# A change to a kernel

A Trainium2 kernel in Tile. Each change is traced through the code before it is run; then its result is given, and at the end why.

## The inputs

From the reference program:

~~~python
D_MODEL = 2048
BATCH = 1
SEQ = 256
DEPTH = 2
N_MIXERS = 2
N_HEADS = 16
HEAD_DIM = D_MODEL // N_HEADS
ROT_DIM = HEAD_DIM // 4
ROPE_THETA = 500000.0
EPS = 1e-6
A_KV_HEADS = 4
IDX_HEADS = 16
IDX_DIM = 64
IDX_ROT_DIM = IDX_DIM // 4
IDX_TOPK_MAX = 256
A_QBLOCK = 128
A_IN = N_HEADS * HEAD_DIM + 2 * A_KV_HEADS * HEAD_DIM + IDX_HEADS * IDX_DIM + IDX_DIM + IDX_HEADS
MOBA_BLOCK = 256
MOBA_TOPK = 3
B_QBLOCK = 32
B_IN = 3 * N_HEADS * HEAD_DIM
D_FF = -(-8 * D_MODEL // (3 * 256)) * 256
N_A = (DEPTH + 1) // 2
N_B = DEPTH // 2
kernel_name = "hybrid_dsa_moba_sandwich_adaln"
_drawn_inputs = setup_inputs
def setup_inputs(seed: int = 0) -> dict:
    key = jax.random.key(seed)
    ks = jax.random.split(key, 13)
    f32 = jnp.float32
    hd = N_HEADS * HEAD_DIM
    x = jax.random.normal(ks[0], (BATCH, SEQ, D_MODEL), f32)
    c = jax.random.normal(ks[1], (BATCH, D_MODEL), f32)
    start = jax.random.randint(ks[2], (BATCH, 1), 0, 4096, dtype=jnp.int32)
    positions = start + jnp.arange(SEQ, dtype=jnp.int32)[None, :]
    a_w_in = jax.random.normal(ks[3], (N_A, D_MODEL, A_IN), f32) * D_MODEL ** -0.5
    a_w_o = jax.random.normal(ks[4], (N_A, hd, D_MODEL), f32) * hd ** -0.5
    b_w_in = jax.random.normal(ks[5], (N_B, D_MODEL, B_IN), f32) * D_MODEL ** -0.5
    b_w_o = jax.random.normal(ks[6], (N_B, hd, D_MODEL), f32) * hd ** -0.5
    ada_w = jax.random.normal(ks[7], (DEPTH, D_MODEL, 6 * D_MODEL), f32) * (0.5 * D_MODEL ** -0.5)
    ada_b = jax.random.normal(ks[8], (DEPTH, 6 * D_MODEL), f32) * 0.01
    norm_g = 1.0 + 0.02 * jax.random.normal(ks[9], (DEPTH, 4, D_MODEL), f32)
    ffn_w_in = jax.random.normal(ks[10], (DEPTH, D_MODEL, 2 * D_FF), f32) * D_MODEL ** -0.5
    ffn_w_out = jax.random.normal(ks[11], (DEPTH, D_FF, D_MODEL), f32) * D_FF ** -0.5
    return {"x": x, "c": c, "positions": positions,
            "a_w_in": a_w_in, "a_w_o": a_w_o, "b_w_in": b_w_in, "b_w_o": b_w_o,
            "ada_w": ada_w, "ada_b": ada_b, "norm_g": norm_g,
            "ffn_w_in": ffn_w_in, "ffn_w_out": ffn_w_out}
def setup_inputs(seed=0):
    import zlib
    import numpy as np
    out = dict(_drawn_inputs(seed))
    spreads = {}
    factors = {}
    for name, (base, spread) in spreads.items():
        noise = np.random.default_rng([zlib.crc32(name.encode()), seed]).standard_normal(out[name].shape)
        drawn = base * np.exp(spread * noise) if base else spread * noise
        out[name] = __import__('jax').numpy.asarray(drawn.astype(out[name].dtype))
    for name, factor in factors.items():
        out[name] = (out[name] * factor).astype(out[name].dtype)
    return out
~~~

## The kernel

This version passes the check below.

~~~python
from contextlib import ExitStack
import numpy as np
import concourse.bass as bass
import concourse.tile as tile
from concourse import mybir
F32 = mybir.dt.float32
F32R = mybir.dt.float32r
I32 = mybir.dt.int32
AF = mybir.ActivationFunctionType
ALU = mybir.AluOpType
AX = mybir.AxisListType
D = 2048
S = 256
P = 128
KT = D // P
DEPTH = 2
N_HEADS = 16
HD = 128
ROT = 32
KV = 4
IH = 16
ID = 64
IROT = 16
TOPK = 64
DFF = 5632
FT = DFF // P
CUTS = (0, 8, 15, 22)
EPS = 1e-6
APART = 4
THETA = 500000.0
QSCALE = float(HD ** -0.5)
ISCALE = float(IH ** -0.5 * ID ** -0.5)
NEG = -3.0e38
RS = 9.0 / 64.0
GONE = -3.4e38
TWO_PI_HI = 6.28125
TWO_PI_MID = float(np.float32(2 * np.pi - 6.28125).view(np.uint32).__and__(np.uint32(0xFFFFE000)).view(np.float32))
TWO_PI_LO = float(np.float32(2 * np.pi - 6.28125 - TWO_PI_MID))
INV_2PI = float(np.float32(1.0 / (2 * np.pi)))
ROUND_MAGIC = 12582912.0
PI_SAFE = 3.1415925
def trunk(ctx, tc, xT, xn, c, c_cols, pos, consts, mod_b, gains, ada, ada_rows, a_small, a_in, a_o, b_in, b_o, f_in, f_out, out):
    nc = tc.nc
    V, A, T, G = nc.vector, nc.scalar, nc.tensor, nc.gpsimd
    one = ctx.enter_context(tc.tile_pool(name="one", bufs=1))
    blk = ctx.enter_context(tc.tile_pool(name="blk", bufs=20))
    wp = ctx.enter_context(tc.tile_pool(name="wp", bufs=4))
    tmp = ctx.enter_context(tc.tile_pool(name="tmp", bufs=4))
    sm = ctx.enter_context(tc.tile_pool(name="sm", bufs=3))
    psum = ctx.enter_context(tc.tile_pool(name="psum", bufs=5, space=bass.MemoryType.PSUM))
    dram = ctx.enter_context(tc.tile_pool(name="dram", bufs=1, space=bass.MemoryType.DRAM))
    psum_a = ctx.enter_context(tc.tile_pool(name="psum_a", bufs=3, space=bass.MemoryType.PSUM))
    def big(dt=F32, shape=(P, 2, 512)):
        return blk.tile(list(shape), dt, tag="blk", name="blk")
    def t2(shape=(P, 2, 256), dt=F32):
        return tmp.tile(list(shape), dt, tag="t2", name="t2")
    def t1(w=S):
        return tmp.tile([P, w], F32, tag="t1", bufs=8, name="t1")
    def soft(shape):
        return tmp.tile(shape, F32, tag="soft", bufs=3, name="soft")
    def bank():
        return psum_a.tile([P, 512], F32, tag="bank", name="bank")
    def acc():
        return psum.tile([P, 512], F32, tag="acc", name="acc")
    c_b = one.tile([P, D], F32, name="c_b")
    c_row = wp.tile([P, D], F32, tag="ada", bufs=2, name="ada")
    nc.sync.dma_start(c_row[0:1, :], c)
    ones_m = one.tile([P, P], F32, name="ones_m")
    V.memset(ones_m, 1.0 / D)
    x_tile = one.tile([P, KT * S], F32, name="x")
    x = x_tile.rearrange("p (k s) -> p k s", k=KT)
    x_tok = x_tile.rearrange("p (t d) -> p t d", t=2)
    for j in range(0, KT, 4):
        nc.sync.dma_start(x[:, j:j + 4, :], xT[:, j:j + 4, :])
    for i in range(4):
        cb = acc()
        T.matmul(cb, ones_m[0:1, :], c_row[0:1, 512 * i:512 * i + 512], start=True, stop=True)
        A.activation(c_b[:, 512 * i:512 * i + 512], cb, AF.Silu, scale=float(D))
    modraw = one.tile([P, DEPTH * 6 * KT], F32, name="modraw")
    modlate = one.tile([P, 2 * KT], F32, name="modlate")
    def small_inputs():
        modb = one.tile([P, DEPTH * 6 * KT], F32, name="modb")
        nc.sync.dma_start(modb, mod_b)
        gain = one.tile([P, DEPTH * 4 * KT], F32, name="gain")
        nc.sync.dma_start(gain, gains)
        cst = one.tile([P, 4], F32, name="cst")
        nc.sync.dma_start(cst, consts)
        c_col = one.tile([P, KT], F32, name="c_col")
        nc.sync.dma_start(c_col, c_cols)
        A.activation(c_col, c_col, AF.Silu)
        return modb, gain, cst, c_col
    jp = t2((P, P))
    G.iota(jp, pattern=[[1, P]], base=0, channel_multiplier=-1, allow_small_or_imprecise_dtypes=True)
    ident = one.tile([P, P], F32, name="ident")
    V.tensor_scalar(ident, jp, 0.0, None, op0=ALU.is_equal)
    scaled_ident = one.tile([P, P], F32, name="scaled_ident")
    V.tensor_scalar(scaled_ident, ident, RS, None, op0=ALU.mult)
    tri1 = one.tile([P, S], F32, name="tri1")
    V.memset(tri1[:, :P], 0.0)
    tri = tri1[:, P:]
    V.tensor_scalar(tri, jp, 0.0, NEG, op0=ALU.is_gt, op1=ALU.mult)
    def rope_tables(col, cos_t, sin_t):
        posi = tmp.tile([P, S], I32, tag="t2", name="posi")
        nc.sync.dma_start(posi, pos.to_broadcast([P, S]))
        ang = t2((P, S))
        V.tensor_copy(ang, posi)
        V.tensor_scalar(ang, ang, cst[:, col:col + 1], None, op0=ALU.mult)
        n = t2((P, S))
        V.tensor_scalar(n, ang, INV_2PI, ROUND_MAGIC, op0=ALU.mult, op1=ALU.add)
        V.tensor_scalar(n, n, ROUND_MAGIC, None, op0=ALU.subtract)
        for part in (TWO_PI_HI, TWO_PI_MID, TWO_PI_LO):
            V.scalar_tensor_tensor(ang, n, -part, ang, op0=ALU.mult, op1=ALU.add)
        V.tensor_scalar(ang, ang, PI_SAFE, -PI_SAFE, op0=ALU.min, op1=ALU.max)
        A.activation(sin_t, ang, AF.Sin)
        A.activation(n, ang, AF.Sin, scale=0.5)
        V.tensor_mul(n, n, n)
        V.tensor_scalar(cos_t, n, -2.0, 1.0, op0=ALU.mult, op1=ALU.add)
        V.tensor_scalar(sin_t, sin_t, cst[:, col + 1:col + 2], None, op0=ALU.mult)
    def mod_col(layer, part, j):
        i = (layer * 6 + part) * KT + j
        return slice(i, i + 1)
    def ada_tile(layer, part, j):
        w = wp.tile([P, D], F32, tag="ada", bufs=2, name="ada")
        nc.sync.dma_start(w, ada[layer, part * KT + j])
        V.scalar_tensor_tensor(w, w, 1.0, c_b, op0=ALU.mult, op1=ALU.mult,
                               accum_out=modraw[:, mod_col(layer, part, j)])
    def ada_halves(part, j):
        for i, sums in enumerate((modraw, modlate)):
            w = big(F32, (P, D // 2))
            nc.sync.dma_start(w, ada[0, part * KT + j, :, i * (D // 2):(i + 1) * (D // 2)])
            V.scalar_tensor_tensor(w, w, 1.0, c_b[:, i * (D // 2):(i + 1) * (D // 2)], op0=ALU.mult, op1=ALU.mult,
                                   accum_out=sums[:, mod_col(0, part, j)])
    row_bank = []
    def ada_row_tile(layer, part, k):
        w = wp.tile([P, D], F32, tag="ada", bufs=2, name="ada")
        nc.sync.dma_start(w, ada_rows[k])
        if k == 0:
            row_bank.append(acc())
        b = row_bank[-1]
        for q in range(4):
            T.matmul(b[32 * q:32 * q + 32, :], c_col[:, k:k + 1].to_broadcast([P, 32]), w[:, 512 * q:512 * q + 512],
                     start=k == 0, stop=k == KT - 1, tile_position=(0, 32 * q))
        if k < KT - 1:
            return
        rows = t2((P, 512))
        A.activation(rows, b, AF.Copy)
        tb = bank()
        for i in range(4):
            T.transpose(tb[:, i * P:(i + 1) * P], rows[:, i * P:(i + 1) * P], ident)
        i = (layer * 6 + part) * KT
        V.tensor_copy(modraw[:, i:i + KT].rearrange("p (q i) -> p q i", q=4),
                      tb.rearrange("p (i q z) -> p q i z", i=4, q=4)[:, :, :, 0])
    class Pace:
        queue = []
        rate = 0.0
        due = 0.0
        ahead = False
    def ada_steps(n):
        for _ in range(min(n, len(Pace.queue))):
            fn, *args = Pace.queue.pop(0)
            fn(*args)
    def pace(parts, rate):
        assert not Pace.queue, len(Pace.queue)
        Pace.queue = [(ada_tile, layer_, p, j) for layer_, p in parts for j in range(KT)]
        Pace.rate, Pace.due = rate, 0.0
    def tick(dma):
        Pace.due += Pace.rate
        while Pace.due >= 1.0 and Pace.queue:
            Pace.due -= 1.0
            with tc.issue_after(dma.ins):
                ada_steps(1)
    def cols(t, layer, part, per):
        i = (layer * per + part) * KT
        return t[:, i:i + KT]
    def scale_cols(layer, part, norm):
        out = sm.tile([P, KT], F32, tag="cols", name="cols", bufs=8)
        V.tensor_add(out, cols(modraw, layer, part, 6), cols(modb, layer, part, 6))
        V.scalar_tensor_tensor(out, out, 1.0, cols(gain, layer, norm, 4), op0=ALU.add, op1=ALU.mult)
        return out
    def shift_cols(layer, part):
        out = sm.tile([P, KT], F32, tag="cols", name="cols", bufs=8)
        V.tensor_add(out, cols(modraw, layer, part, 6), cols(modb, layer, part, 6))
        return out
    def gate_cols(layer, part, norm):
        out = sm.tile([P, KT], F32, tag="cols", name="cols", bufs=8)
        V.tensor_add(out, cols(modraw, layer, part, 6), cols(modb, layer, part, 6))
        V.tensor_mul(out, out, cols(gain, layer, norm, 4))
        return out
    def row_of(col):
        b = bank()
        T.transpose(b[:KT, :P], col, ident)
        sb = sm.tile([KT, P], F32, tag="row", name="row", bufs=1)
        A.activation(sb, b[:KT, :P], AF.Copy, scale=RS)
        d = dram.tile([1, D], F32, tag="row", name="row_d", bufs=2)
        nc.sync.dma_start(d.rearrange("o (k p) -> (o k) p", p=P), sb)
        halves = [big(F32, (P, D // 2)) for _ in range(2)]
        for i, half in enumerate(halves):
            nc.sync.dma_start(half, d[:, i * (D // 2):(i + 1) * (D // 2)].to_broadcast([P, D // 2]))
        return [halves[g // 2][:, 512 * (g % 2):512 * (g % 2) + 512] for g in range(4)]
    def split(dst_hi, dst_lo, src):
        A.activation(dst_hi, src, AF.Copy)
        V.tensor_sub(dst_lo, src, dst_hi)
    def load_split(src, kk, width, own=False, after=None):
        raw = wp.tile([P, kk, width], F32, tag="raw", bufs=5, name="raw")
        dma = nc.sync.dma_start(raw, src)
        if own:
            hi, lo = (big(F32R, (P, kk, width)) for _ in range(2))
        else:
            hi = wp.tile([P, kk, width], F32R, tag="hi", bufs=4, name="hi")
            lo = wp.tile([P, kk, width], F32R, tag="lo", bufs=4, name="lo")
        if after:
            with tc.issue_after(after[0].ins):
                A.activation(hi, raw, AF.Copy)
            with tc.issue_after(after[1].ins):
                V.tensor_sub(lo, raw, hi)
        elif Pace.ahead:
            with tc.high_priority(offset=100):
                split(hi, lo, raw)
        else:
            split(hi, lo, raw)
        tick(dma)
        return hi, lo
    class Group:
        def __init__(self, srcs, kk, widths, hs, half=False, new=acc, lone=False):
            self.srcs, self.kk, self.widths, self.hs, self.half = srcs, kk, widths, hs, half
            self.lone = lone
            if half and lone:
                self.acc = [new()[:, :S] for _ in widths]
            elif half:
                self.banks = [new() for _ in widths[::2]]
                self.acc = [self.banks[i // 2][:w, (i % 2) * S:(i % 2 + 1) * S] for i, w in enumerate(widths)]
            else:
                self.acc = [new() for _ in widths]
            self.nk = kk * len(srcs)
        def part(self, i, fs, hi, lo):
            def each():
                for f in fs:
                    o = sum(self.widths[:f])
                    for r in range(self.kk):
                        k = i * self.kk + r
                        yield f, self.acc[f], self.widths[f], k, self.hs(k), hi[:, r, o:o + self.widths[f]], lo[:, r, o:o + self.widths[f]]
            def wide(ends):
                for f, a, w, k, h, w_hi, _ in each():
                    if (k == self.nk - 1) == ends:
                        T.matmul(a[:w, :], w_hi, h, start=k == 0, stop=k == self.nk - 1)
            if self.half:
                for f, a, w, k, h, w_hi, w_lo in each():
                    first = k == 0 and (self.lone or f % 2 == 0)
                    T.matmul(a, w_hi, h[:, :S], start=first, stop=False, skip_group_check=True)
                    T.matmul(a, w_hi, h[:, S:], start=False, stop=False, skip_group_check=True)
                for f, a, w, k, h, w_hi, w_lo in each():
                    T.matmul(a, w_lo, h[:, :S], start=False, stop=k == self.nk - 1, skip_group_check=True)
                return
            wide(False)
            for f, a, w, k, h, _, w_lo in each():
                T.matmul(a[:w, S:], w_lo, h[:, :S], start=False, stop=False)
            wide(True)
        def load(self, i, own=False, after=None):
            return load_split(self.srcs[i], self.kk, sum(self.widths), own, after)
        def step(self, i, halves=None):
            hi, lo = halves or self.load(i)
            self.part(i, range(len(self.widths)), hi, lo)
        def run(self, apart=1):
            n = len(self.srcs) - apart
            for i in range(n):
                self.step(i)
            last = [load_split(self.srcs[i], self.kk, sum(self.widths)) for i in range(n, n + apart)]
            for f in range(len(self.widths)):
                for i, (hi, lo) in enumerate(last):
                    self.part(n + i, [f], hi, lo)
            return self
    def evac(dst, g, f, scale=1.0):
        a, w = g.acc[f], g.widths[f]
        if g.half:
            A.activation(dst, a, AF.Copy, scale=scale)
            return
        r = t1()
        A.activation(r[:w], a[:w, S:], AF.Copy, scale=scale)
        if scale == 1.0:
            V.tensor_add(dst, a[:w, :S], r[:w])
        else:
            V.scalar_tensor_tensor(dst, a[:w, :S], scale, r[:w], op0=ALU.mult, op1=ALU.add)
    class TokenGroup:
        def __init__(self, srcs, kk, hs, new=(acc, acc)):
            self.srcs, self.kk, self.hs = srcs, kk, hs
            self.accs = [f() for f in new]
            self.nk = kk * len(srcs)
        def load(self, i, own=False, after=None):
            return load_split(self.srcs[i], self.kk, 512, own, after)
        def part(self, i, ts, hi, lo):
            for t in ts:
                for r in range(self.kk):
                    k = i * self.kk + r
                    h = self.hs(k)
                    for c in (0, S):
                        T.matmul(self.accs[t], h[:, c + t * P:c + (t + 1) * P], hi[:, r, :],
                                 start=k == 0 and c == 0, stop=False)
            for t in ts:
                for r in range(self.kk):
                    k = i * self.kk + r
                    T.matmul(self.accs[t], self.hs(k)[:, t * P:(t + 1) * P], lo[:, r, :],
                             start=False, stop=k == self.nk - 1)
        def step(self, i, halves=None):
            hi, lo = halves or self.load(i)
            self.part(i, range(2), hi, lo)
        def run(self, apart=0, waiting=()):
            n = len(self.srcs) - apart
            for i in range(n):
                self.step(i)
                while i == 1 and waiting:
                    waiting.pop(0)()
            self.left = [(i, *self.load(i)) for i in range(n, len(self.srcs))]
            return self
        def close(self, t):
            for i, hi, lo in self.left:
                self.part(i, [t], hi, lo)
        def out(self):
            v = big()
            for t in range(2):
                A.activation(v[:, t, :], self.accs[t], AF.Copy)
            return v
    def rsqrt_cols(v, n=2):
        y = sm.tile([P, n], F32, tag="ny", name="ny")
        z = sm.tile([P, n], F32, tag="nu", name="nu")
        m = sm.tile([P, n], F32, tag="nm", name="nm")
        V.tensor_scalar(y.bitcast(I32), v.bitcast(I32), -0.5, 1597463007.0, op0=ALU.mult, op1=ALU.add)
        V.tensor_scalar(m, v, RS, None, op0=ALU.mult)
        for w in (v, m):
            for t in range(n):
                c = slice(t, t + 1)
                V.scalar_tensor_tensor(z[:, c], y[:, c], w[:, c], y[:, c], op0=ALU.mult, op1=ALU.mult)
            V.scalar_tensor_tensor(z, z, -10.0 / 3.0, z, op0=ALU.add, op1=ALU.mult)
            V.scalar_tensor_tensor(y, z, 5.0, y, op0=ALU.add, op1=ALU.mult)
        return y
    def by_token(y):
        rb = bank()
        for t in range(2):
            T.matmul(rb[:, t * P:(t + 1) * P], y[:, t:t + 1].to_broadcast([P, P]), scaled_ident, start=True, stop=True)
        r = tmp.tile([P, S], F32, tag="r", bufs=1, name="r")
        A.activation(r, rb[:, :S], AF.Copy)
        return r
    def pick(ps, i):
        return ps.rearrange("p (t c) -> p t c", t=4)[:, 2 * i:2 * i + 2, 0]
    def sum_rows(ps, i, sq, start=True, stop=True):
        for t in range(2):
            T.matmul(ps[:, (2 * i + t) * P:(2 * i + t + 1) * P], sq[:, t * P:(t + 1) * P], ones_m,
                     start=start and t == 0, stop=stop and t == 1, skip_group_check=True)
    def bc(r, n):
        return r[:, None, :].to_broadcast([P, n, S])
    def x_norm():
        ps = bank()
        for j in range(0, KT, 2):
            sq = t2()
            A.activation(sq, x[:, j:j + 2, :], AF.Square)
            V.tensor_add(sq[:, 0, :], sq[:, 0, :], sq[:, 1, :])
            sum_rows(ps, 0, sq[:, 0, :], j == 0, j == KT - 2)
        v = sm.tile([P, 2], F32, tag="x2", bufs=1, name="x2")
        V.tensor_scalar(v, pick(ps, 0), EPS, None, op0=ALU.add)
        return by_token(rsqrt_cols(v)), v
    class Tail:
        def __init__(self, g_c, x2=None):
            self.row, self.x2, self.y = row_of(g_c), x2, None
            self.st = sm.tile([P, 6, 4], F32, tag="st", name="st", bufs=2)
            self.r1, self.r2 = [None] * 2, [None] * 2
        def take(self, g, grp, ts=(0, 1), kept=None):
            if self.y is None:
                self.y = kept or []
            if len(self.y) == g:
                self.y.append(big())
            for t in ts:
                self.one(g, t, grp.accs[t], kept)
            if g == 2:
                n = 2 if self.x2 is None else 6
                self.three = sm.tile([P, 6], F32, tag="three", name="three", bufs=2)
                V.tensor_reduce(self.three[:, :n], self.st[:, :n, 0:3], axis=AX.X, op=ALU.add)
                V.tensor_scalar(self.three[:, 0:2], self.three[:, 0:2], D * EPS, None, op0=ALU.add)
        def one(self, g, t, y, kept):
            out = self.y[g][:, t, :]
            if kept:
                s = t2((P, 512))
                V.tensor_add(s, y, out)
                y = s
            sums = [self.st[:, 2 * i + t, g:g + 1] for i in range(3)]
            A.activation(t2((P, 512)), y, AF.Square, accum_out=sums[0])
            V.tensor_mul(out, y, self.row[g])
            if self.x2 is not None:
                V.scalar_tensor_tensor(t2((P, 512)), out, 1.0, x_tok[:, t, 512 * g:512 * g + 512], op0=ALU.mult,
                                       op1=ALU.mult, accum_out=sums[1])
                A.activation(t2((P, 512)), out, AF.Square, accum_out=sums[2])
        def total(self, i, t, scale):
            v = sm.tile([P, 1], F32, tag="tot%d" % i, name="tot")
            n = 2 * i + t
            V.tensor_scalar(v, self.st[:, n, 3:4], self.three[:, n:n + 1], scale, op0=ALU.add, op1=ALU.mult)
            return v
        def norms(self, t):
            r1 = self.r1[t] = rsqrt_cols(self.total(0, t, 1.0 / D), 1)
            if self.x2 is None:
                return
            xy, gg = self.total(1, t, 2.0 / D), self.total(2, t, 1.0 / D)
            v = sm.tile([P, 1], F32, tag="nv", name="nv")
            V.scalar_tensor_tensor(v, gg, r1, xy, op0=ALU.mult, op1=ALU.add)
            V.scalar_tensor_tensor(v, v, r1, self.x2[:, t:t + 1], op0=ALU.mult, op1=ALU.add)
            V.tensor_scalar(v, v, EPS, None, op0=ALU.max)
            self.r2[t] = rsqrt_cols(v, 1)
        def add_to_x(self, t, f, w):
            xs = x_tok[:, t, f:f + w]
            y = self.y[f // 512][:, t, f % 512:f % 512 + w]
            V.scalar_tensor_tensor(xs, y, self.r1[t], xs, op0=ALU.mult, op1=ALU.add)
            return xs
        def finish(self, grp, kept):
            for t in range(2):
                grp.close(t)
                self.take(3, grp, [t], kept)
                self.norms(t)
                for g in range(4):
                    xs = self.add_to_x(t, 512 * g, 512)
                    nc.sync.dma_start(out[t * P:(t + 1) * P, 512 * g:512 * g + 512], xs)
    def cross(tail, last, kept, a_c, s_c, groups, squares):
        h = []
        gs = groups(lambda k: h[k // 2][:, k % 2, :])
        halves = [g.load(0, own=True) for g in gs]
        a_r = sm.tile([P, KT], F32, tag="cols", name="cols", bufs=8)
        V.tensor_scalar(a_r, a_c, RS, None, op0=ALU.mult)
        scaled = {}
        def unit(jj, t):
            w = 256 if jj < 2 else 512
            if w == 256 or jj % 2 == 0:
                xs = tail.add_to_x(t, 256 * jj, w)
                scaled[t] = t1() if w == 256 else t2((P, 512))
                A.activation(scaled[t], xs, AF.Copy, scale=tail.r2[t])
            b = bank()
            for i in range(2):
                c = P * i + (256 * jj) % w
                T.transpose(b[:, i * P:(i + 1) * P], scaled[t][:, c:c + P], ident)
            if t == 0:
                h.append(big(F32R))
            f = t1().rearrange("p (i s) -> p i s", i=2)
            for i in range(2):
                c = slice(2 * jj + i, 2 * jj + i + 1)
                V.tensor_scalar(f[:, i, :], b[:, i * P:(i + 1) * P], a_r[:, c], s_c[:, c], op0=ALU.mult, op1=ALU.add)
            split(h[jj][:, :, t * P:(t + 1) * P], h[jj][:, :, S + t * P:S + (t + 1) * P], f)
        def parts(jj, t):
            for g, hl in zip(gs, halves):
                g.part(jj, [t], *hl)
        for t in range(2):
            last.close(t)
            tail.take(3, last, [t], kept)
            tail.norms(t)
            unit(0, t)
            parts(0, t)
        for jj in range(1, KT // 2):
            halves = [g.load(jj) for g in gs]
            for t in range(2):
                unit(jj, t)
                parts(jj, t)
        x2 = None
        if squares:
            sx = sm.tile([P, 2, 4], F32, tag="sx", name="sx", bufs=1)
            for t in range(2):
                for g in range(4):
                    A.activation(t2((P, 512)), x_tok[:, t, 512 * g:512 * g + 512], AF.Square, accum_out=sx[:, t, g:g + 1])
            x2 = sm.tile([P, 2], F32, tag="x2", bufs=1, name="x2")
            V.tensor_reduce(x2, sx, axis=AX.X, op=ALU.add)
            V.tensor_scalar(x2, x2, 1.0 / D, EPS, op0=ALU.mult, op1=ALU.add)
        return h, gs, x2
    SWAP16 = [(i + 16) % 32 for i in range(32)]
    SWAP8 = [(i + 8) % 16 if i < 16 else i for i in range(32)]
    def rope_heads(t):
        q, s, u = t1(), t1(), t1()
        for j in range(4):
            A.activation(q[ROT * j:ROT * (j + 1), :], t[0:ROT, j, :], AF.Copy)
        V.stream_shuffle(out=s, in_=q, mask=SWAP16)
        V.tensor_mul(s, s, sin_q)
        V.tensor_mul(u, q, cos_q)
        V.tensor_add(u, u, s)
        for j in range(4):
            A.activation(t[0:ROT, j, :], u[ROT * j:ROT * (j + 1), :], AF.Copy)
    def rope_index(t, m):
        s = t2()[:, :m, :]
        V.stream_shuffle(out=s, in_=t, mask=SWAP8)
        V.tensor_mul(s, s, bc(sin_i, m))
        u = t2()[:, :m, :]
        V.tensor_mul(u, t, bc(cos_i, m))
        V.tensor_add(t, u, s)
    def attend(q, v, heads, o_tiles, mask0, mask1):
        o_tiles += [big(F32R) for _ in range(2)]
        first = bank()
        for n, (qi, kt, vc, h) in enumerate(heads):
            T.matmul(first[:, n * P:(n + 1) * P], q[:, qi, 0:P], kt[:, 0:P], start=True, stop=True)
        second = []
        for half in range(2):
            b = bank()
            for n in range(2):
                qi, kt, vc, h = heads[2 * half + n]
                T.matmul(b[:, n * S:(n + 1) * S], q[:, qi, P:2 * P], kt, start=True, stop=True)
            second.append(b)
        def softmax(ps, m, width, mask):
            p = soft([P, m, width])
            mx = sm.tile([P, m], F32, tag="mx", name="mx")
            rs = sm.tile([P, m], F32, tag="rs", name="rs")
            for i in range(m):
                V.tensor_tensor_reduce(p[:, i, :], ps[:, i * width:(i + 1) * width], mask, 1.0, NEG, ALU.add, ALU.max,
                                       mx[:, i:i + 1])
            V.tensor_scalar(mx, mx, -1.0, None, op0=ALU.mult)
            for i in range(m):
                A.activation(p[:, i, :], p[:, i, :], AF.Exp, bias=mx[:, i:i + 1], accum_out=rs[:, i:i + 1])
            V.reciprocal(rs, rs)
            for i in range(m):
                A.activation(p[:, i, :], p[:, i, :], AF.Copy, scale=rs[:, i:i + 1])
            return p
        p0 = softmax(first, 4, P, mask0)
        for half in range(2):
            p1 = softmax(second[half], 2, S, mask1)
            for n in range(2):
                qi, kt, vc, h = heads[2 * half + n]
                pt = bank()
                T.transpose(pt[:, 0:P], p0[:, 2 * half + n, :], ident)
                T.transpose(pt[:, P:2 * P], p1[:, n, 0:P], ident)
                T.transpose(pt[:, 2 * P:3 * P], p1[:, n, P:2 * P], ident)
                ps = tmp.tile([P, 3 * P], F32, tag="pT", bufs=2, name="pT")
                A.activation(ps, pt[:, :3 * P], AF.Copy)
                o = bank()
                T.matmul(o[:, 0:S], v[:, 0, vc], ps[:, 0:S], start=True, stop=False)
                T.matmul(o[:, P:S], v[:, 1, vc], ps[:, S:S + P], start=False, stop=True)
                dst = o_tiles[h // 2]
                split(dst[:, h % 2, :S], dst[:, h % 2, S:], o[:, :S])
    def ffn_groups(layer, which):
        return lambda hs: [TokenGroup([f_in[layer, n, i] for i in range(KT // 2)], 2, hs) for n in which]
    def activate(grp, act):
        uts = []
        for t in range(2):
            gt, ut = t1(), t1()
            A.activation(gt, grp.accs[t][:, 256:], AF.Silu)
            V.tensor_mul(ut, grp.accs[t][:, :256], gt)
            uts.append(ut)
        def turn():
            b = bank()
            for t in range(2):
                for i in range(2):
                    T.transpose(b[:, i * S + t * P:i * S + (t + 1) * P], uts[t][:, i * P:(i + 1) * P], ident)
            split(act[:, :, :S], act[:, :, S:], b.rearrange("p (i s) -> p i s", i=2))
        return turn
    def ffn(layer, h, first, tail):
        hs = lambda k: h[k // 2][:, k % 2, :]
        ready = list(first)
        parts = list(zip(CUTS, CUTS[1:]))
        kept = []
        for n, (start, end) in enumerate(parts):
            acts, waiting = [], []
            for i in range(start, end):
                grp = ready.pop(0) if ready else ffn_groups(layer, [i])(hs)[0].run(waiting=waiting)
                acts.append(big(F32R))
                waiting.append(activate(grp, acts[-1]))
            ends = n == len(parts) - 1
            if ends:
                tail = tail()
            for g in range(4):
                grp = TokenGroup([f_out[layer, g, i] for i in range(start, end)], 2,
                                 lambda k: acts[k // 2][:, k % 2, :]).run(APART if ends and g == 3 else 0, waiting)
                if ends and g < 3:
                    tail.take(g, grp, kept=kept)
                elif not ends:
                    if n == 0:
                        kept.append(big())
                    for t in range(2):
                        if n == 0:
                            A.activation(kept[g][:, t, :], grp.accs[t], AF.Copy)
                        else:
                            V.tensor_add(kept[g][:, t, :], grp.accs[t], kept[g][:, t, :])
        return tail, grp, kept
    def ada_in(jj):
        for j in (2 * jj, 2 * jj + 1):
            for p in (1, 0):
                ada_halves(p, j)
    ada_in(0)
    modb, gain, cst, c_col = small_inputs()
    r, x2 = x_norm()
    cos_q = one.tile([P, S], F32, name="cos_q")
    sin_q = one.tile([P, S], F32, name="sin_q")
    h = []
    hs = lambda k: h[k // 2][:, k % 2, :]
    grp_i = [Group([a_in[n, i] for i in range(8)], 2, [P] * 4, hs, half=True) for n in range(2)]
    grp_k = Group([a_in[2, i] for i in range(8)], 2, [P] * 4, hs, half=True, new=bank)
    grp_v = TokenGroup([a_in[3, i] for i in range(8)], 2, hs, (acc, bank))
    qi_t = [big(F32, (P, 4, S)) for _ in range(2)]
    for jj in range(KT // 2):
        if jj == 2:
            rope_tables(0, cos_q, sin_q)
        if jj == 5:
            index = big(F32, (P, 4, S))
            cos_i, sin_i = index[:, 0, :], index[:, 1, :]
            rope_tables(2, cos_i, sin_i)
        if jj < KT // 2 - 1:
            ada_in(jj + 1)
        j = 2 * jj
        a_c = sm.tile([P, 2], F32, tag="ac", name="ac")
        s_c = sm.tile([P, 2], F32, tag="sc", name="sc")
        cs = slice(KT + j, KT + j + 2)
        V.tensor_add(a_c, modraw[:, cs], modb[:, cs])
        V.tensor_add(s_c, modraw[:, j:j + 2], modb[:, j:j + 2])
        V.tensor_add(a_c, a_c, modlate[:, cs])
        V.tensor_add(s_c, s_c, modlate[:, j:j + 2])
        V.scalar_tensor_tensor(a_c, a_c, 1.0, gain[:, j:j + 2], op0=ALU.add, op1=ALU.mult)
        ht = big(F32R)
        f = t2()
        V.tensor_mul(f, x[:, j:j + 2, :], bc(r, 2))
        for i in range(2):
            A.activation(f[:, i, :], f[:, i, :], AF.Identity, scale=a_c[:, i:i + 1], bias=s_c[:, i:i + 1])
        split(ht[:, :, :S], ht[:, :, S:], f)
        h.append(ht)
        for g in grp_i:
            g.step(jj)
        grp_k.step(jj)
        grp_v.step(jj)
    for i in range(4):
        evac(qi_t[0][:, i, :], grp_i[0], i)
    grp_s = Group([a_small[i] for i in range(2)], 8, [ID + IH], hs, half=True)
    for i in range(2):
        grp_s.step(i)
    Pace.ahead = True
    pace([(0, 4), (0, 3)], 0.75)
    rows = [(ada_row_tile, 0, 2, k) for k in range(KT)]
    Pace.queue = [t for i in range(4) for t in Pace.queue[2 * i:2 * i + 2] + rows[4 * i:4 * i + 4]] + Pace.queue[8:]
    Pace.due = 5.0
    ada_steps(3)
    ki_t = t2()[:, 0:1, :]
    sw = t1()
    evac(sw[0:ID + IH], grp_s, 0)
    nc.sync.dma_start(ki_t[0:ID, 0, :], sw[0:ID])
    nc.sync.dma_start(ki_t[ID:2 * ID, 0, :], sw[0:ID])
    rope_index(ki_t, 1)
    wi_ps = bank()
    for t in range(2):
        T.transpose(wi_ps[:, t * IH:(t + 1) * IH], sw[ID:ID + IH, t * P:(t + 1) * P], ident[ID:ID + IH, ID:ID + IH])
    wi = sm.tile([P, 2 * IH], F32, tag="wi", bufs=1, name="wi")
    A.activation(wi, wi_ps[:, :2 * IH], AF.Copy, scale=ISCALE)
    for n in range(2):
        for i in range(4):
            if n:
                evac(qi_t[n][:, i, :], grp_i[n], i)
        for i in (0, 2):
            rope_index(qi_t[n][:, i:i + 2, :], 2)
    k_t = big(F32, (P, 4, S))
    for i in range(4):
        evac(k_t[:, i, :], grp_k, i)
    v_t = grp_v.out()
    masks = []
    for t in range(2):
        width = (t + 1) * P
        isc = index[:, 2 + t, :width]
        for quad in range(IH // 4):
            for i in range(2):
                b = bank()
                for n in range(2):
                    pair = 2 * quad + n
                    T.matmul(b[:, n * width:(n + 1) * width],
                             qi_t[pair // 4][i * ID:(i + 1) * ID, pair % 4, t * P:(t + 1) * P],
                             ki_t[i * ID:(i + 1) * ID, 0, :width], start=True, stop=True)
                rl = t2((P, 2, width))
                A.activation(rl, b[:, :2 * width].rearrange("p (m w) -> p m w", m=2), AF.Relu)
                for n in range(2):
                    col = t * IH + 2 * (2 * quad + n) + i
                    if quad == 0 and i == 0 and n == 0:
                        V.tensor_scalar(isc, rl[:, 0, :], wi[:, col:col + 1], None, op0=ALU.mult)
                    else:
                        V.scalar_tensor_tensor(isc, rl[:, n, :], wi[:, col:col + 1], isc, op0=ALU.mult, op1=ALU.add)
        V.tensor_add(isc[:, t * P:], isc[:, t * P:], tri)
        for _ in range(TOPK // 8):
            m8 = sm.tile([P, 8], F32, tag="m8", name="m8")
            V.max(out=m8, in_=isc)
            V.match_replace(out=isc, in_to_replace=m8, in_values=isc, imm_value=GONE)
        V.tensor_scalar(isc, isc, -3.35e38, NEG, op0=ALU.is_gt, op1=ALU.mult)
        V.tensor_tensor(isc[:, t * P:], isc[:, t * P:], tri, op=ALU.min)
        masks.append(isc)
    for t in range(2):
        nc.sync.dma_start(x_tok[:, t, :], xn[t * P:(t + 1) * P, :])
    rope_heads(k_t)
    o_t = []
    for hg in range(4):
        q_t = big(F32, (P, 4, S))
        g = Group([a_in[4 + hg, i] for i in range(8)], 2, [P] * 4, hs, half=True).run()
        for i in range(4):
            evac(q_t[:, i, :], g, i, QSCALE)
        rope_heads(q_t)
        attend(q_t, v_t,
               [(i, k_t[:, hg, :], slice(hg * HD, (hg + 1) * HD), 4 * hg + i) for i in range(4)],
               o_t, *masks)
    def out_proj(w, o_t, tail):
        for g in range(4):
            grp = TokenGroup([w[g, i] for i in range(8)], 2, lambda k: o_t[k // 2][:, k % 2, :]).run(APART if g == 3 else 0)
            if g < 3:
                tail.take(g, grp)
        return tail, grp, None
    Pace.ahead = False
    Pace.rate = 0.5
    end = out_proj(a_o, o_t, Tail(gate_cols(0, 2, 1), x2))
    h, first, x2 = cross(*end, scale_cols(0, 4, 2), shift_cols(0, 3), ffn_groups(0, (0, 1)), True)
    pace([(0, 5), (1, 1), (1, 0), (1, 2)], 0.36)
    end = ffn(0, h, first, lambda: Tail(gate_cols(0, 5, 3), x2))
    def b_group(n, hs, new=acc):
        return Group([b_in[n, i] for i in range(8)], 2, [P] * 4, hs, new=new)
    def v_groups(which):
        return lambda hs: [TokenGroup([b_in[8 + n, i] for i in range(8)], 2, hs) for n in which]
    h, first, x2 = cross(*end, scale_cols(1, 1, 0), shift_cols(1, 0), v_groups((0, 1)), True)
    hs = lambda k: h[k // 2][:, k % 2, :]
    pace([(1, 4), (1, 3)], 0.5)
    o_t = []
    v_ready = [g.out() for g in first]
    for hg in range(4):
        k_t = big(F32, (P, 4, S))
        q_t = big(F32, (P, 4, S))
        g = b_group(4 + hg, hs).run()
        for i in range(4):
            evac(k_t[:, i, :], g, i)
        rope_heads(k_t)
        g = b_group(hg, hs).run()
        for i in range(4):
            evac(q_t[:, i, :], g, i, QSCALE)
        rope_heads(q_t)
        v_t = v_ready.pop(0) if v_ready else v_groups([hg])(hs)[0].run().out()
        attend(q_t, v_t,
               [(i, k_t[:, i, :], slice(i * HD, (i + 1) * HD), 4 * hg + i) for i in range(4)],
               o_t, tri, tri1)
    end = out_proj(b_o, o_t, Tail(gate_cols(1, 2, 1), x2))
    h, first, _ = cross(*end, scale_cols(1, 4, 2), shift_cols(1, 3), ffn_groups(1, (0, 1)), False)
    pace([(1, 5)], 0.12)
    tail, last, kept = ffn(1, h, first, lambda: Tail(gate_cols(1, 5, 3)))
    tail.finish(last, kept)
def _chunks(w, kk=2):
    k, n = w.shape
    return np.ascontiguousarray(w.reshape(k // (P * kk), kk, P, n // 512, 512).transpose(3, 0, 2, 1, 4))
def _columns(v):
    return np.ascontiguousarray(v.reshape(-1, P).T)
def _constants():
    out = np.zeros((P, 4), np.float32)
    def fill(col, base, half):
        f = np.float32(THETA) ** (-np.arange(half, dtype=np.float32) / np.float32(half))
        out[base:base + half, col] = f
        out[base + half:base + 2 * half, col] = f
        out[base:base + half, col + 1] = -1.0
        out[base + half:base + 2 * half, col + 1] = 1.0
    for n in range(P // ROT):
        fill(0, ROT * n, ROT // 2)
    fill(2, 0, IROT // 2)
    fill(2, ID, IROT // 2)
    return out
def kernel(x, c, positions, a_w_in, a_w_o, b_w_in, b_w_o, ada_w, ada_b, norm_g, ffn_w_in, ffn_w_out):
    import concourse.bacc as bacc
    from concourse.bass_utils import run_bass_kernel_spmd
    x, c, positions, a_w_in, a_w_o, b_w_in, b_w_o, ada_w, ada_b, norm_g, ffn_w_in, ffn_w_out = (
        np.asarray(v) for v in
        (x, c, positions, a_w_in, a_w_o, b_w_in, b_w_o, ada_w, ada_b, norm_g, ffn_w_in, ffn_w_out))
    aw = a_w_in[0]
    n_q, n_kv, n_qi = N_HEADS * HD, KV * HD, IH * ID
    q0, k0, v0, i0 = 0, n_q, n_q + n_kv, n_q + 2 * n_kv
    ki0 = i0 + n_qi
    a_in = _chunks(np.concatenate([aw[:, i0:ki0], aw[:, k0:v0], aw[:, v0:i0], aw[:, q0:k0]], axis=1))
    a_small = np.ascontiguousarray(aw[:, ki0:ki0 + ID + IH].reshape(2, 8, P, ID + IH).transpose(0, 2, 1, 3))
    f_in = []
    for l in range(DEPTH):
        u = ffn_w_in[l][:, :DFF].reshape(D, DFF // 256, 1, 256)
        g = ffn_w_in[l][:, DFF:].reshape(D, DFF // 256, 1, 256)
        f_in.append(_chunks(np.concatenate([u, g], axis=2).reshape(D, 2 * DFF)))
    f_out = [_chunks(ffn_w_out[l]) for l in range(DEPTH)]
    arrays = {
        "xT": np.ascontiguousarray(x[0].T.reshape(KT, P, S).transpose(1, 0, 2)),
        "xn": np.ascontiguousarray(x[0]),
        "c": np.ascontiguousarray(c),
        "c_cols": _columns(c),
        "pos": np.ascontiguousarray(positions),
        "consts": _constants(),
        "mod_b": _columns(ada_b),
        "gains": _columns(norm_g),
        "ada": np.ascontiguousarray(ada_w.transpose(0, 2, 1)).reshape(DEPTH, 6 * KT, P, D),
        "ada_rows": np.ascontiguousarray(ada_w[0].reshape(KT, P, 6, D)[:, :, 2, :]),
        "a_small": a_small,
        "a_in": a_in,
        "a_o": _chunks(a_w_o[0]),
        "b_in": _chunks(b_w_in[0]),
        "b_o": _chunks(b_w_o[0]),
        "f_in": np.stack(f_in),
        "f_out": np.stack(f_out),
    }
    nc = bacc.Bacc("TRN2", target_bir_lowering=False, num_devices=1)
    args = [nc.dram_tensor(n, a.shape, mybir.dt.from_np(a.dtype), kind="ExternalInput").ap() for n, a in arrays.items()]
    out = nc.dram_tensor("out", (S, D), F32, kind="ExternalOutput").ap()
    with tile.TileContext(nc) as tc, ExitStack() as ctx:
        trunk(ctx, tc, *args, out)
    r = run_bass_kernel_spmd(nc, [arrays], core_ids=[0])
    return np.asarray(r.results[0]["out"])[None]
~~~

## The check

Each version is built for the chip and then run in the instruction-level simulator with its race detector on. The run must end, and the outputs must be finite and agree with the reference within bounds. A version can fail by a data race, a semaphore race, a deadlock, NaN or inf, wrong values, a read of memory that it has not written, or a refusal by the build. The simulator fills memory that was never written with NaN and refuses most reads of bytes that still belong to an earlier tile. Tile gives a tile its slot at its first write; tiles of one tag take their slots in the order in which the code first writes them, while other ready work may be reordered; a deadlock over slots is found when the kernel is built. The race detector takes semaphore waits and drains, with what follows from them, as order. Queue order serves between TensorE's matmuls and transposes, except in the row-tile case below; on another engine it does not order a compute instruction's write after an earlier compute instruction's read, whatever the distance. It also counts as data races, when nothing orders them, two engines on one PSUM bank and 32-partition quadrant, reads included; two matmuls from different row tiles of one tiling mode into one bank and quadrant; and two Pool instructions in which different Q7 cores both read or both write the same 16 partitions, the cores being counted from each operand's start partition. A wait on an engine's compute instruction covers its earlier compute instructions. Most reads of SBUF or PSUM bytes last written under another tensor's name are refused, padding included.

## Change 1, to the kernel above

~~~diff
--- before.py
+++ after.py
@@ -27,6 +27,7 @@
 CUTS = (0, 8, 15, 22)
 EPS = 1e-6
 APART = 4
+WARM = 10
 THETA = 500000.0
 QSCALE = float(HD ** -0.5)
 ISCALE = float(IH ** -0.5 * ID ** -0.5)
@@ -198,13 +199,15 @@
             nc.sync.dma_start(half, d[:, i * (D // 2):(i + 1) * (D // 2)].to_broadcast([P, D // 2]))
         return [halves[g // 2][:, 512 * (g % 2):512 * (g % 2) + 512] for g in range(4)]
     def split(dst_hi, dst_lo, src):
-        A.activation(dst_hi, src, AF.Copy)
-        V.tensor_sub(dst_lo, src, dst_hi)
-    def load_split(src, kk, width, own=False, after=None):
+        return A.activation(dst_hi, src, AF.Copy), V.tensor_sub(dst_lo, src, dst_hi)
+    def load_split(src, kk, width, own=None, after=None):
         raw = wp.tile([P, kk, width], F32, tag="raw", bufs=5, name="raw")
         dma = nc.sync.dma_start(raw, src)
-        if own:
+        if own == "blk":
             hi, lo = (big(F32R, (P, kk, width)) for _ in range(2))
+        elif own == "ada":
+            both = wp.tile([P, 2, kk, width], F32R, tag="ada", bufs=2, name="ada")
+            hi, lo = both[:, 0], both[:, 1]
         else:
             hi = wp.tile([P, kk, width], F32R, tag="hi", bufs=4, name="hi")
             lo = wp.tile([P, kk, width], F32R, tag="lo", bufs=4, name="lo")
@@ -218,7 +221,8 @@
                 split(hi, lo, raw)
         else:
             split(hi, lo, raw)
-        tick(dma)
+        if not own and not after:
+            tick(dma)
         return hi, lo
     class Group:
         def __init__(self, srcs, kk, widths, hs, half=False, new=acc, lone=False):
@@ -255,7 +259,7 @@
             for f, a, w, k, h, _, w_lo in each():
                 T.matmul(a[:w, S:], w_lo, h[:, :S], start=False, stop=False)
             wide(True)
-        def load(self, i, own=False, after=None):
+        def load(self, i, own=None, after=None):
             return load_split(self.srcs[i], self.kk, sum(self.widths), own, after)
         def step(self, i, halves=None):
             hi, lo = halves or self.load(i)
@@ -285,7 +289,7 @@
             self.srcs, self.kk, self.hs = srcs, kk, hs
             self.accs = [f() for f in new]
             self.nk = kk * len(srcs)
-        def load(self, i, own=False, after=None):
+        def load(self, i, own=None, after=None):
             return load_split(self.srcs[i], self.kk, 512, own, after)
         def part(self, i, ts, hi, lo):
             for t in ts:
@@ -314,13 +318,17 @@
         def close(self, t):
             for i, hi, lo in self.left:
                 self.part(i, [t], hi, lo)
+        def warm(self, other, n):
+            i, hi, _ = self.left[-1]
+            for r in range(n):
+                T.matmul(other.accs[0], self.hs(i * self.kk)[:, :P], hi[:, 0, :], start=True, stop=True)
         def out(self):
             v = big()
             for t in range(2):
                 A.activation(v[:, t, :], self.accs[t], AF.Copy)
             return v
     def rsqrt_cols(v, n=2):
-        y = sm.tile([P, n], F32, tag="ny", name="ny")
+        y = sm.tile([P, n], F32, tag="ny", name="ny", bufs=5)
         z = sm.tile([P, n], F32, tag="nu", name="nu")
         m = sm.tile([P, n], F32, tag="nm", name="nm")
         V.tensor_scalar(y.bitcast(I32), v.bitcast(I32), -0.5, 1597463007.0, op0=ALU.mult, op1=ALU.add)
@@ -330,8 +338,8 @@
                 c = slice(t, t + 1)
                 V.scalar_tensor_tensor(z[:, c], y[:, c], w[:, c], y[:, c], op0=ALU.mult, op1=ALU.mult)
             V.scalar_tensor_tensor(z, z, -10.0 / 3.0, z, op0=ALU.add, op1=ALU.mult)
-            V.scalar_tensor_tensor(y, z, 5.0, y, op0=ALU.add, op1=ALU.mult)
-        return y
+            end = V.scalar_tensor_tensor(y, z, 5.0, y, op0=ALU.add, op1=ALU.mult)
+        return y, end
     def by_token(y):
         rb = bank()
         for t in range(2):
@@ -356,7 +364,7 @@
             sum_rows(ps, 0, sq[:, 0, :], j == 0, j == KT - 2)
         v = sm.tile([P, 2], F32, tag="x2", bufs=1, name="x2")
         V.tensor_scalar(v, pick(ps, 0), EPS, None, op0=ALU.add)
-        return by_token(rsqrt_cols(v)), v
+        return by_token(rsqrt_cols(v)[0]), v
     class Tail:
         def __init__(self, g_c, x2=None):
             self.row, self.x2, self.y = row_of(g_c), x2, None
@@ -393,32 +401,50 @@
             V.tensor_scalar(v, self.st[:, n, 3:4], self.three[:, n:n + 1], scale, op0=ALU.add, op1=ALU.mult)
             return v
         def norms(self, t):
-            r1 = self.r1[t] = rsqrt_cols(self.total(0, t, 1.0 / D), 1)
+            r1, end = rsqrt_cols(self.total(0, t, 1.0 / D), 1)
+            self.r1[t] = r1
             if self.x2 is None:
-                return
+                return end
             xy, gg = self.total(1, t, 2.0 / D), self.total(2, t, 1.0 / D)
             v = sm.tile([P, 1], F32, tag="nv", name="nv")
             V.scalar_tensor_tensor(v, gg, r1, xy, op0=ALU.mult, op1=ALU.add)
             V.scalar_tensor_tensor(v, v, r1, self.x2[:, t:t + 1], op0=ALU.mult, op1=ALU.add)
             V.tensor_scalar(v, v, EPS, None, op0=ALU.max)
-            self.r2[t] = rsqrt_cols(v, 1)
+            self.r2[t], end = rsqrt_cols(v, 1)
+            return end
         def add_to_x(self, t, f, w):
             xs = x_tok[:, t, f:f + w]
             y = self.y[f // 512][:, t, f % 512:f % 512 + w]
             V.scalar_tensor_tensor(xs, y, self.r1[t], xs, op0=ALU.mult, op1=ALU.add)
             return xs
         def finish(self, grp, kept):
+            n = 2
+            grp.close(0)
+            self.take(3, grp, [0], kept)
+            end = self.norms(0)
+            grp.close(1)
+            sums = [acc() for _ in range(n)]
+            for g in range(n):
+                T.matmul(sums[g], ident, x_tok[:, 1, 512 * g:512 * g + 512], start=True, stop=False)
+            with tc.issue_after(end.ins):
+                self.take(3, grp, [1], kept)
+                self.norms(1)
             for t in range(2):
-                grp.close(t)
-                self.take(3, grp, [t], kept)
-                self.norms(t)
+                if t:
+                    diag = t1()[:, :P]
+                    V.tensor_scalar(diag, ident, self.r1[1], None, op0=ALU.mult)
                 for g in range(4):
-                    xs = self.add_to_x(t, 512 * g, 512)
+                    xs = x_tok[:, t, 512 * g:512 * g + 512]
+                    if t and g < n:
+                        T.matmul(sums[g], diag, self.y[g][:, t, :], start=False, stop=True)
+                        A.activation(xs, sums[g], AF.Copy)
+                    else:
+                        self.add_to_x(t, 512 * g, 512)
                     nc.sync.dma_start(out[t * P:(t + 1) * P, 512 * g:512 * g + 512], xs)
     def cross(tail, last, kept, a_c, s_c, groups, squares):
         h = []
         gs = groups(lambda k: h[k // 2][:, k % 2, :])
-        halves = [g.load(0, own=True) for g in gs]
+        halves = [[g.load(jj, own=own) for g in gs] for jj, own in enumerate(("ada", "blk"))]
         a_r = sm.tile([P, KT], F32, tag="cols", name="cols", bufs=8)
         V.tensor_scalar(a_r, a_c, RS, None, op0=ALU.mult)
         scaled = {}
@@ -435,23 +461,36 @@
             if t == 0:
                 h.append(big(F32R))
             f = t1().rearrange("p (i s) -> p i s", i=2)
-            for i in range(2):
-                c = slice(2 * jj + i, 2 * jj + i + 1)
-                V.tensor_scalar(f[:, i, :], b[:, i * P:(i + 1) * P], a_r[:, c], s_c[:, c], op0=ALU.mult, op1=ALU.add)
-            split(h[jj][:, :, t * P:(t + 1) * P], h[jj][:, :, S + t * P:S + (t + 1) * P], f)
+            c, d = (slice(2 * jj + i, 2 * jj + i + 1) for i in range(2))
+            V.tensor_scalar(f[:, 0, :], b[:, :P], a_r[:, c], s_c[:, c], op0=ALU.mult, op1=ALU.add)
+            A.activation(f[:, 1, :], b[:, P:2 * P], AF.Identity, scale=a_r[:, d], bias=s_c[:, d])
+            return split(h[jj][:, :, t * P:(t + 1) * P], h[jj][:, :, S + t * P:S + (t + 1) * P], f)
         def parts(jj, t):
-            for g, hl in zip(gs, halves):
+            for g, hl in zip(gs, halves[jj]):
                 g.part(jj, [t], *hl)
-        for t in range(2):
-            last.close(t)
-            tail.take(3, last, [t], kept)
-            tail.norms(t)
-            unit(0, t)
-            parts(0, t)
-        for jj in range(1, KT // 2):
-            halves = [g.load(jj) for g in gs]
+        last.close(0)
+        tail.take(3, last, [0], kept)
+        end = tail.norms(0)
+        unit(0, 0)
+        last.close(1)
+        last.warm(gs[0], WARM)
+        with tc.issue_after(end.ins):
+            tail.take(3, last, [1], kept)
+        unit(1, 0)
+        parts(0, 0)
+        parts(1, 0)
+        end = tail.norms(1)
+        after = unit(0, 1)
+        with tc.issue_after(end.ins):
+            unit(1, 1)
+        parts(0, 1)
+        parts(1, 1)
+        for jj in range(2, KT // 2):
+            halves.append([g.load(jj, after=after if jj == 2 else None) for g in gs])
+            with tc.issue_after(end.ins):
+                for t in range(2):
+                    unit(jj, t)
             for t in range(2):
-                unit(jj, t)
                 parts(jj, t)
         x2 = None
         if squares:
~~~

### Trace

1. Hunks in order.
- `WARM = 10`.
- `split` returns its two instructions. `load_split` gains `own` "blk"/"ada"; "ada" takes one `[P,2,kk,width]` F32R tile of tag `ada`, bufs 2. `tick` is skipped when `own` or `after` is set.
- `load` defaults change to None.
- `warm`: n matmuls into `other.accs[0]`, start and stop True.
- `rsqrt_cols`: tag `ny` bufs 5, returns `(y, end)`; `x_norm` and `norms` follow.
- `finish`: two extra `acc` banks `sums`, matmuls with `ident` and `diag`.
- `cross`: halves preloaded for jj 0 (ada) and jj 1 (blk); `unit` reads PSUM tile `b` from VectorE and ScalarE; new order with `issue_after`.

2. Space. `both` is 2·2·512·4 = 8192 B; the `ada` slot is 2048·4 = 8192 B. No growth. `ny` adds two small padded slots.

3. Queue drain, `assert not Pace.queue`. Can the lost ticks leave items?
- First pace: 32 + 16 rows = 48, less 3 by `ada_steps(3)` = 45. due starts at 5. Four Groups give 32 loads × 0.75 = 24, total 29. `out_proj` gives 32 × 0.5 = 16, total 45. The queue is empty before `cross`, and parts (0,4), (0,3) are written before `scale_cols(0,4,2)`.
- Second pace: 64 items at 0.36. ffn loads: 20 groups × 8 = 160 plus 4 × 22 = 88, so 248 × 0.36 = 89.
- Third: 32 items at 0.5 over more than 64 loads. Fourth: 16 items at 0.12, 248 × 0.12 = 29.
- (0,5) must precede the `gate_cols(0,5,3)` call; those ticks lie inside `ffn` and are unchanged.

Every queue is empty on entry to each `cross`, so no `ada_tile` competes for `ada` there.

4. Tag `ada`. Two `both` tiles fill both slots. They are released after `parts(0,1)`, and the next `ada_tile` comes after the next `pace`. The previous holders are finished `ada_tile` buffers whose readers depend only on `c_b`. Both halves are written by `split` before `part` reads them.

5. Tag `acc`, 5 slots, in `cross`. `last` holds A0, A1. `close(0)` and `take(3,…,[0])` free A0. `warm` first-writes `gs[0].accs[0]`. `parts(0,0)` writes `gs[0].accs[0]` and `gs[1].accs[0]`. Live set: A1, g0a0, g1a0, then g0a1, g1a1 at `parts(0,1)`, five at most. A1's release needs only `close(1)` and `take`, which precede these in code.

Do the warm values survive? `parts(0,0)` issues `start=k == 0 and c == 0` on the whole `[P,512]` bank. The Trainium skill, "PSUM — Partial Sum Buffer", says a first matmul clears the written-bits and overwrites, so the warm result is replaced. Both warm operands are F32R tiles already written: `hs(i*kk)` is an `o_t` or `acts` tile, and `hi` comes from `left[-1]`.

6. Tags `hi`/`lo`, 4 slots. `last.left` holds APART = 4 pairs until `close(1)` and `warm` end. The jj 2 loads need two slots. Their splits are queued after `split` of `unit(0,1)`, which is later than `warm` in code. `warm` waits on an `acc` slot and on operands written earlier, not on the jj 2 loads, so no cycle forms. The `raw` tiles of jj 0 and 1 are freed by splits into ada/blk, independent of `hi`.

7. Tag `blk`, 20 slots.
- Cross after `out_proj`: `o_t` 8, `y` 4, `row` halves 2, blk halves 4 = 18 (two groups × hi, lo). The old code also held 4 here. `h[0]` makes 19.
- `unit(0,0)` precedes `close(1)`, as in the old code, so at most 19 are live. `h[1]` comes after `take(…,[1])`, when `o_t` and the rows can be released by earlier code. `index`, `k_t` and `v_t` are dead by then.
- Cross after `ffn`: `acts` 7 (15..22), `kept` 4, rows 2, halves 4, `h[0]` = 18. The old `h` (8 tiles) is released once the last up-projection group ends.

The count stays within 20.

8. The changed `unit`. `b = bank()` is one 2 KiB bank over all 128 partitions. After the two transposes:
- `V.tensor_scalar(f[:, 0, :], b[:, :P], …)` reads columns 0..127.
- `A.activation(f[:, 1, :], b[:, P:2 * P], AF.Identity, …)` reads columns 128..255.

Two engines read one bank and the same quadrants. The PSUM page cited in step 5 warns that this collides even for reads of disjoint columns, and the check counts it. Does anything order them? No data edge joins them: the `f` halves are disjoint and `a_r`, `s_c` are only read. The order has to come from Tile, which serializes any two-engine pair on the same bank within one tensor. Both operands are slices of the single tile `b`, so that rule covers them. A second reader pair on one tile already exists in `Tail.one`: `A.activation(…, y, AF.Square)` and `V.tensor_mul(out, y, …)` with `y = grp.accs[t]`. That pair relies on the same tracker.

The ScalarE operands `a_r[:, d]` and `s_c[:, d]` are fp32 `[128,1]` SBUF pointers, which is legal. `f` is `[P,2,128]`, and both halves are written before `split`.

9. Values in the new order. `unit(jj,t)` sets `scaled[t]` on the same call for jj 0 and 1 (w 256). For jj = 2, w = 512 and f = 512: `y[1]`, columns 0..511. jj = 3 reuses `scaled[t]` at c = 256 + 128i. jj = 7 reuses jj 6's tile. `h.append` at t = 0 runs in the order 0, 1, 2 … 7. `parts(1,0)` (k 2, 3) follows `parts(0,0)` on token half 0, whose `h` columns are written.

Tag `t2`, 4 slots: `scaled[0]` and `scaled[1]` live across two jj, and no other t2 tile is written in that loop. `ny`: r1[0], r2[0], r1[1], r2[1] are all live, 4 ≤ 5. `t1`, 8 slots, holds short-lived tiles only.

10. `issue_after` edges. Each names an instruction earlier in program order on its own engine: `end` on VectorE, `after[0]` on ScalarE, `after[1]` on VectorE. All edges run forward, so they add no cycle. With `after` set only at jj == 2, both groups use it.

11. `finish`. `sums` take 2 `acc` slots beside A1, three live.
- `matmul(sums[g], ident, x_tok[:,1,…], start=True)` gives x, reading before any t = 1 update.
- `matmul(sums[g], diag, y[g][:,1,:], start=False)` adds r1·y, with `diag = ident·r1[1]` per partition. That equals `add_to_x`, which also multiplies by `r1` alone.
- g = 0, 1 use different banks, so no start clears the other's bits.
- `y[0]`, `y[1]` are the `kept` tiles overwritten by `take(0)`, `take(1)`.
- Both matmuls are F32 × F32, and a diagonal product adds little rounding.
- `A.activation(xs, sums[g])` writes `x_tok` after the matmul read it; it depends on the closing matmul of the same bank.

12. Weighing. No certain fault was found: the slot counts close at 19/20, 5/5 and 2/2. The riskiest new access is the ScalarE read `b[:, P:2 * P]` beside the VectorE read `b[:, :P]`. It is closed by `b = bank()` making both slices of one tile, which Tile serializes. A slot deadlock from reordering remains a lesser possibility. The version is forecast to pass.

Verdict before the run: it passes the check (chance of passing: 72 in 100).

### Result

The version passed the check.

## Why change 1 passed

A near version deadlocked:

~~~text
DeadlockException: Deadlock detected!
Tile raw_4309 (needed by I-4310, InstDMACopy from kernel.py::205) is waiting for a slot of tag 'raw' (without tag= or offset=, a tile's tag is its name) of pool 'wp' (bufs=5); all of that tag's slots are held by raw_4191, raw_4197, raw_4250, raw_4256, raw_4303.
Tile ny_4134 (needed by I-4137, InstTensorScalarPtr from kernel.py::334) is waiting for a slot of tag 'ny' (without tag= or offset=, a tile's tag is its name) of pool 'sm' (bufs=3); all of that tag's slots are held by ny_3994, ny_4013, ny_4115.
If the tiles on a line above must be live at the same time, raise bufs= for their tag or give some of them another tag.
[cut]
~~~

From that version to this one:

~~~diff
--- before.py
+++ after.py
@@ -329,5 +329,5 @@
             return v
     def rsqrt_cols(v, n=2):
-        y = sm.tile([P, n], F32, tag="ny", name="ny")
+        y = sm.tile([P, n], F32, tag="ny", name="ny", bufs=5)
         z = sm.tile([P, n], F32, tag="nu", name="nu")
         m = sm.tile([P, n], F32, tag="nm", name="nm")
~~~

The weakest place is the lifetime of the `ny` tiles in the reordered `cross`. Each `rsqrt_cols` call returns its `y`, and `norms` calls it twice per token half, so `r1[0]`, `r2[0]`, `r1[1]` and `r2[1]` are four tiles of one tag.

In the passing kernel `unit(0, 0)` also came before `norms(1)`, and `r1[0]` and `r2[0]` were also read up to `unit(6, 0)`, with three slots. In code order four tiles overlapped there too. The later readers of `r1[0]`, however, are the `add_to_x(0, …)` calls, which update `x_tok` in place, take no new tile and need nothing from `norms(1)`, so Tile was free to run them early and release `r1[0]` for `r2[1]`. No run shows that schedule.

The near version's message names that count: `ny_4134` waits for tag `ny` of pool `sm` (bufs=3), held by `ny_3994`, `ny_4013` and `ny_4115`. These are likely `r1[0]`, `r2[0]` and `r1[1]`, with `r2[1]` waiting. `r2[1]` is needed by `unit(0, 1)`, and with `after=after if jj == 2` the jj 2 splits queue behind that unit's `split`, while `with tc.issue_after(end.ins)` puts the VectorE work of every later `unit`, including the last readers of `r1[0]`, behind the end of `norms(1)`. By the code, that edge is the new link, since `end` is itself the last write of `r2[1]`: the holders cannot finish before the fourth tile is written. The `raw` line follows from the blocked splits.

The rule comes from the message: tiles that must be live together need as many slots. `bufs=5` on `ny` gives five for four.

On a chip. No chip run of this version is shown, and a pass in the simulator leaves that open.

The trace in hindsight. Step 9 decided it: four live `ny` tiles against five slots. It took one sentence, and step 12 ranked the PSUM read pair as the riskiest access instead.

Steps checked again, both of which hold:
- Step 7, "blk halves 4 = 18 (two groups × hi, lo)": 8 + 4 + 2 + 4 = 18 holds, as does 18 after `ffn`.
- Step 9, "`t1` … holds short-lived tiles only" holds in `cross`; no count is false.

Step 8 rested on Tile serializing two engines on one tile's bank; the run showed no race there. The run also settles the `blk`, `acc` and `ada` counts as free of deadlock. Step 10, "they add no cycle", holds only given enough `ny` slots.

To carry over. When a change adds `issue_after` edges that put the last readers of earlier tiles behind the producer of a later tile of the same tag, count all those tiles as live together and compare the count with that tag's `bufs`.
